# A change to a kernel

A Trainium2 kernel in raw Bass. Each change is traced through the code before it is run; then its result is given, and at the end why.

## The inputs

From the reference program:

~~~python
D_MODEL = 1024
BATCH = 1
SEQ = 128
DEPTH = 2
DEC_BATCH = 1
DEC_SEQ = 1024
PAST_LEN = 128
GRID_W = 64
EPS = 1e-6
CHUNK = 64
Q_BLOCK = 128
MLA_HEADS = 4
Q_LORA = 256
KV_LORA = 128
NOPE_DIM = 64
ROPE_DIM = 32
MLA_V_DIM = 64
ROPE_BASE = 10000.0
MLA_SCALE = (NOPE_DIM + ROPE_DIM) ** -0.5
GLA_HEADS = 4
GLA_DK = 64
GLA_DV = 64
GLA_GATE_RANK = 16
GLA_TAU = 16.0
GDN_HEADS = 8
GDN_DK = 64
GDN_DV = 64
CONV_W = 3
N_EXPERTS = 16
EXPERT_FF = 1024
EC_CAPACITY = 2
MLA_W = MLA_HEADS * MLA_V_DIM
GLA_QK = GLA_HEADS * GLA_DK
GLA_W = GLA_HEADS * GLA_DV
GDN_QK = GDN_HEADS * GDN_DK
GDN_W = GDN_HEADS * GDN_DV
MIX_W = MLA_W + GLA_W + GDN_W
IN_SIZES = (Q_LORA, KV_LORA, ROPE_DIM,
            GLA_QK, GLA_QK, GLA_W, 2 * GLA_GATE_RANK, GLA_W,
            GDN_QK, GDN_QK, GDN_W, GDN_W, 2 * GDN_HEADS, 2 * GDN_HEADS)
IN_DIM = sum(IN_SIZES)
kernel_name = 'hybrid_mla_gla_gdn_ec_flow_step'
~~~

The reference program's inputs, by name, type and shape:

~~~text
x_prompt: float32 [1, 128, 1024]
x_sample: float32 [1, 1024, 1024]
cache_ckv: float32 [1, 2, 128, 128]
cache_krope: float32 [1, 2, 128, 32]
state_gla: float32 [1, 2, 2, 4, 64, 64]
state_gdn: float32 [1, 2, 2, 8, 64, 64]
c: float32 [1, 1024]
c_ctx: float32 [1024]
w_in: float32 [2, 1024, 3552]
mla_q_norm: float32 [2, 256]
mla_wq_b: float32 [2, 256, 384]
mla_kv_norm: float32 [2, 128]
mla_wkv_b: float32 [2, 128, 512]
gla_wg: float32 [2, 2, 16, 256]
gla_bg: float32 [2, 2, 256]
gla_out_norm: float32 [2, 64]
gdn_conv: float32 [2, 3, 1536]
gdn_a_log: float32 [2, 2, 8]
gdn_dt_bias: float32 [2, 2, 8]
gdn_out_norm: float32 [2, 64]
w_out: float32 [2, 1024, 1024]
w_mod: float32 [2, 1024, 6144]
b_mod: float32 [2, 6144]
sandwich_norms: float32 [2, 4, 1024]
w_router: float32 [2, 1024, 16]
w_e1: float32 [2, 16, 1024, 1024]
w_e3: float32 [2, 16, 1024, 1024]
w_e2: float32 [2, 16, 1024, 1024]
~~~

## The kernel

This version passes the check below. Parts that the changes do not touch are left out, as marked.

~~~python
from contextlib import ExitStack, contextmanager
import numpy as np
import concourse.bass as bass
from concourse import mybir
F32 = mybir.dt.float32
I32 = mybir.dt.int32
U32 = mybir.dt.uint32
ALU = mybir.AluOpType
ACT = mybir.ActivationFunctionType
AX = mybir.AxisListType
P = 128
D = 1024
KD = D // P
# ... lines 14 to 17 left out
ROWS = SEQ + DEC
TILES = ROWS // P
EPS = 1e-6
GRID_W = 64
H_MLA, NOPE, ROPE, VD = 4, 64, 32, 64
QL, KVL = 256, 128
# ... lines 24 to 26 left out
H_GLA, GK = 4, 64
# ... lines 28 to 30 left out
GQ = H_GLA * GK
DQ = H_GDN * GK
IN_DIM = 3552
C_QLAT, C_KVLAT, C_KROPE = 0, 256, 384
C_GQ, C_GK, C_GV, C_GLR, C_GZ = 416, 672, 928, 1184, 1216
C_DQ, C_DK, C_DV, C_DZ, C_DB, C_DA = 1472, 1984, 2496, 3008, 3520, 3536
E_N = 16
# ... lines 38 to 41 left out
CAP = CAP_S + CAP_P
# ... lines 43 to 53 left out
    def restart(self):
        self.count = 0
# ... lines 56 to 58 left out
    def sb(self, name, shape, dt=F32):
        return self.ctx.enter_context(self.nc.sbuf_tensor(f"{self.name}_{name}", shape, dt))
    def ps(self, name, shape, dt=F32):
        return self.ctx.enter_context(self.nc.psum_tensor(f"{self.name}_{name}", shape, dt))
    def sem(self, name):
        s = self.ctx.enter_context(self.nc.semaphore(f"{self.name}_{name}"))
        self.sems.append(s)
        if not name.endswith("_steps"):
            self.shared(len(self.sems)).sem_inc(s, 1)
        return s
# ... lines 69 to 76 left out
        st = Stage(nc, name, ctx)
# ... lines 78 to 91 left out
        loaded, zeroed, stored = st.sem("loaded"), st.sem("zeroed"), st.sem("stored")
        with st.block() as block:
            @block.vector
            def _(dve):
                dve.memset(B.zero[:], 0.0).then_inc(zeroed, 1)
                dve.memset(B.ones[:], 1.0).then_inc(zeroed, 1)
                dve.memset(B.eps[:], EPS).then_inc(zeroed, 1)
# ... lines 99 to 111 left out
COLS = [[(C_KVLAT, 160), (C_GLR, 32), (C_DB, 32)], [(C_DQ, 512)], [(C_DK, 512)], [(C_DV, 512)], [(C_GQ, 512)],
        [(C_GV, 256), (C_GZ, 256)], [(C_DZ, 512)], [(C_QLAT, 256)]]
WIDE = 4 * 512
def proj_row(t):
    return 1 if isinstance(t, int) and t == 0 else t * P + 2
# ... lines 117 to 125 left out
def front(nc, T, B, l):
# ... lines 127 to 129 left out
    GB, GL = 2 * H_GDN, 2 * GQ
# ... lines 131 to 140 left out
    with stage(nc, "front") as st:
# ... lines 142 to 147 left out
        row, bias = st.sb("row", [P, 512]), st.sb("bias", [P, 512])
        colT, gainT = st.sb("colT", [P, 2, 4, KD]), st.sb("gainT", [P, 2, KD])
        ss = st.sb("ss", [P, TILES])
# ... lines 151 to 154 left out
        wkv, bg, gain = st.sb("wkv", [P, 512]), st.sb("bg", [P, GL]), st.sb("gain", [P, KVL])
# ... lines 156 to 159 left out
        gates, alog, dt = st.sb("gates", [P, TILES, 2 * GB]), st.sb("alog", [P, GB]), st.sb("dt", [P, GB])
        eb, ab = st.sb("eb", [P, 2, TILES, GB]), st.sb("ab", [P, TILES, GB])
        acc, macc = st.ps("acc", [P, 2, 512]), st.ps("macc", [P, 512])
        tr = st.ps("tr", [P, 5, 512])
# ... lines 164 to 167 left out
        xhat = flat(keysT)[:, 0:3 * D].rearrange("p (s d) -> p s d", s=3)
        sq = flat(values)[:, 0:2 * D].rearrange("p (s d) -> p s d", s=2)
        ksq = flat(values)[:, 0:TILES * KVL].rearrange("p (t c) -> p t c", t=TILES)
        turned = tr[:, 0:4, :].rearrange("p (s b) (k c) -> p s (b k) c", s=2, c=P)
# ... lines 172 to 180 left out
        w_in, w_used = ([st.sem(f"{x}{s}") for s in range(2)] for x in ("w_in", "w_used"))
        mw_in, mw_used = [st.sem(f"mw_in{s}") for s in range(4)], st.sem("mw_used")
        stored, t_in, y_out = [st.sem(f"stored{i}") for i in range(3)], [st.sem(f"t_in{i}") for i in range(2)], [st.sem(f"y_out{i}") for i in range(2)]
        wc_in, la_out, side_out = [st.sem(f"wc_in{i}") for i in range(2)], [st.sem(f"la_out{i}") for i in range(2)], st.sem("side_out")
        exp_done, silu_done, mod_done, row_done, rs_done, xhat_done, tr_done, xm_done, prod_done, evicted = (st.sem(x) for x in (
            "exp_done", "silu_done", "mod_done", "row_done", "rs_done", "xhat_done", "tr_done", "xm_done", "prod_done", "evicted"))
# ... lines 187 to 192 left out
        asem, dsem, psem = st.sem("act_steps"), st.sem("dve_steps"), st.sem("pool_steps")
        with st.block() as block:
            @block.sync
            def _(sp):
# ... lines 197 to 251 left out
                def store_conv(i):
# ... lines 253 to 257 left out
                    dst = T["qkv"][3 * g * P:(3 * g + 3) * P, p * 512:(p + 1) * 512].rearrange("(t p) c -> p t c", p=P)
# ... lines 259 to 327 left out
            def _(pe):
                def turn(t):
                    pe.wait_ge(xhat_done, t + 2)
                    if t >= 2:
                        pe.wait_ge(xm_done, KD * (t - 1) + 1)
                    for k in range(KD):
                        mm = pe.transpose(turned[:, t % 2, k, :], xhat[:, t % 3, k * P:(k + 1) * P], B.ident)
                    mm.then_inc(tr_done, 1)
# ... lines 336 to 350 left out
                def unit(n, t):
                    U = n * TILES + t
                    size = sum(c for _, c in COLS[n])
# ... lines 354 to 396 left out
                turn(0)
                turn(1)
# ... lines 399 to 401 left out
                for t in range(TILES):
                    unit(0, t)
                    if t + 2 < TILES:
                        turn(t + 2)
# ... lines 406 to 412 left out
            @block.gpsimd
            def _(pool):
                own, step = psem, Steps()
                def conv(i):
# ... lines 417 to 420 left out
                    pool.wait_ge(t_in[s], taps_ready(i))
# ... lines 422 to 424 left out
                    pool.tensor_tensor(x[:, 0], x[:, 0], x[:, 2], ALU.add).then_inc(mixed, 1)
                for i in range(9):
                    conv(i)
            @block.scalar
            def _(act):
                own, step = asem, Steps()
                win = T["w_in"][l].rearrange("(k p) n -> p k n", p=P)
                def evict(n, t):
                    U = n * TILES + t
                    size = sum(c for _, c in COLS[n])
                    act.wait_ge(prod_done, U + 2)
                    if n == 0:
                        act.activation(c0[:, t, :], acc[:, U % 2, 0:size], ACT.Copy).then_inc(evicted, 1)
                    else:
                        v = U - TILES
# ... lines 440 to 446 stand in the diff
                            act.dma_start(T["proj"][r:r + P, at:at + k], out[:, b, c:c + k]).then_inc(stored[b], 16)
                            c += k
                    if t == TILES - 1 and n + 2 < len(COLS):
                        c = 0
                        for at, k in COLS[n + 2]:
                            act.dma_start(w[:, n % 2, :, c:c + k], win[:, :, at:at + k]).then_inc(w_in[n % 2], 16)
                            c += k
                act.wait_ge(cond_in, 33)
                act.activation(e[:], cond[:], ACT.Exp, scale=-1.0).then_inc(exp_done, 1)
                for t in range(TILES):
                    if t >= 2:
                        act.wait_ge(own, t - 1)
                    act.activation(sq[:, t % 2], B.x[:, t, :], ACT.Square, accum_out=ss[:, t:t + 1]).then_inc(own, step())
                act.wait_ge(own, step.n)
                act.activation(ss[:], ss[:], ACT.Ln, bias=B.eps[:, 0:1], scale=1.0 / D).then_inc(own, step())
                act.wait_ge(own, step.n)
                act.activation(ss[:], ss[:], ACT.Exp, scale=-0.5).then_inc(rs_done, 1)
                act.wait_ge(const_in, 16 * 8 + 1)
                act.activation(alog[:], alog[:], ACT.Exp).then_inc(own, step())
                for t in range(TILES):
                    evict(0, t)
                    act.wait_ge(evicted, t + 2)
                    act.activation(ksq[:, t, :], kin[:, t, :], ACT.Square, accum_out=krs[:, t:t + 1]).then_inc(own, step())
                act.wait_ge(own, step.n)
                act.activation(krs[:], krs[:], ACT.Ln, bias=B.eps[:, 0:1], scale=1.0 / KVL).then_inc(own, step())
                act.wait_ge(own, step.n)
                act.activation(krs[:], krs[:], ACT.Exp, scale=-0.5).then_inc(krs_done, 1)
                act.activation(eb[:, 0], ba[:, :, 0:GB], ACT.Exp, scale=-1.0).then_inc(e_done, 1)
                act.wait_ge(ba_done, 2)
                act.activation(eb[:, 1], ab[:], ACT.Exp, scale=-1.0).then_inc(e_done, 1)
                act.wait_ge(e_done, 3)
                act.activation(eb[:, 1], eb[:, 1], ACT.Ln, bias=B.ones[:, 0:1]).then_inc(ln_done, 1)
                def la_logs(t):
                    act.wait_ge(logit_v, t + 2)
                    act.activation(absl[:], absl[:], ACT.Exp, scale=-1.0).then_inc(own, step())
                    act.wait_ge(own, step.n)
                    act.activation(absl[:], absl[:], ACT.Ln, bias=B.ones[:, 0:1]).then_inc(labs_a, 1)
                def conv_silu(i):
                    x = taps[:, i % 2]
                    act.wait_ge(conv_done, i + 2)
                    if i >= 6:
                        act.activation(x[:, 1], x[:, 1], ACT.Silu).then_inc(sq_done, 1)
# ... lines 489 to 510 left out
            def _(dve):
# ... lines 512 to 519 left out
                def normalise(t):
                    if t == 0:
                        dve.wait_ge(rs_done, 2)
                    if t >= 3:
                        dve.wait_ge(tr_done, t - 3 + 2)
                    dve.tensor_scalar(xhat[:, t % 3], B.x[:, t, :], ss[:, t:t + 1], None, ALU.mult).then_inc(xhat_done, 1)
                def modulate(t):
                    c = 0 if t == 0 else 1
                    dve.wait_ge(tr_done, t + 2)
                    for k in range(KD):
                        dve.tensor_scalar(xmT[:, k, t * P:(t + 1) * P], turned[:, t % 2, k, :], B.scale[:, c, 0, k:k + 1],
                                          B.shift[:, c, 0, k:k + 1], ALU.mult, ALU.add).then_inc(xm_done, 1)
# ... lines 532 to 563 left out
                scaled = krs[:].unsqueeze(2).to_broadcast([P, TILES, KVL])
# ... lines 565 to 635 left out
                def head_norms(i):
                    x = taps[:, i % 2]
                    dve.wait_ge(sq_done, i + 2)
                    dve.tensor_reduce(hss[:], x[:, 0].rearrange("p t (h e) -> p (t h) e", e=GK), AX.X, ALU.add).then_inc(hss_done, 1)
                    dve.wait_ge(hrs_done, i + 2)
                    if i < 3:
                        dve.tensor_scalar(hss[:], hss[:], float(GK) ** -0.5, None, ALU.mult).then_inc(own, step())
                        dve.wait_ge(own, step.n)
                    y = x[:, 1].rearrange("p t (h e) -> p (t h) e", e=GK)
                    dve.tensor_tensor(y, y, hss[:].unsqueeze(2).to_broadcast([P, 3 * H_GDN, GK]), ALU.mult).then_inc(y_done, 1)
# ... lines 646 to 651 left out
CH = 64
GROUPS = 5
KEYS_W = 10 * P
def scan(nc, T, B, l):
    H, G, PR = H_GDN, H_GLA, H_GDN // 2
# ... lines 657 to 665 left out
    turn = {}
# ... lines 667 to 676 left out
    with stage(nc, "scan") as st:
# ... lines 678 to 691 left out
        RD = st.sb("RD", [P, 2, 4, 2, PR])
# ... lines 693 to 703 left out
        pA, pR, ring = st.ps("pA", [P, 4, 512]), st.ps("pR", [P, 2, 512]), st.ps("ring", [P, 2, 512])
# ... lines 705 to 718 left out
        gainT, ss = st.sb("gainT", [P, 2]), st.sb("ss", [P, TILES])
        mx, top, den, rden = (st.sb(x, [P, 2]) for x in ("mx", "top", "den", "rden"))
# ... lines 721 to 724 left out
        asem = st.sem("act_steps")
        dec = qk[:, :, 0:DQ]
        ident, cumB, strB, m64, dsel = B.ident, B.masks[:, 2, :], B.masks[:, 3, :], B.half_mask, B.dsel
        qk_in, gl_in, s_in = (st.sem(x) for x in ("qk_in", "gl_in", "s_in"))
        gate_in, v_in = ([st.sem(f"{x}{i}") for i in range(2)] for x in ("gate_in", "v_in"))
# ... lines 730 to 735 left out
        RD_v, P_v, TT_v, VN_v, t1_v, s_v, o_v, gq_v, gA_v, sg_v = (st.sem(x) for x in (
            "RD_v", "P_v", "TT_v", "VN_v", "t1_v", "s_v", "o_v", "gq_v", "gA_v", "sg_v"))
# ... lines 738 to 741 left out
        dsem = st.sem("dve_steps")
# ... lines 743 to 745 left out
        before, after = [quad(0), quad(3)], [quad(1), quad(2)]
# ... lines 747 to 750 left out
        with st.block() as block:
# ... lines 752 to 1200 left out
                def turned(g, i, which, made, done):
                    act.wait_ge(made, halves[g][i] + 2)
                    act.activation(kq[:, which, 8 * i:8 * i + 8, :].rearrange("p j c -> p (j c)"), two_banks(i), ACT.Copy).then_inc(done, 1)
# ... lines 1204 to 1417 left out
            def _(dve):
                own, step = dsem, Steps()
                def state_gates(g):
                    dve.wait_ge(gate_in[g % 2], 64 * (g // 2) + 65)
                    for d in range(2):
                        src = la[half(d), g % 2, 0:chunks[g] * H].rearrange("p (m r a) -> p a m r", r=PR, a=2)
                        for a in range(2):
                            ins = dve.tensor_copy(RD[half(d), a, 0:chunks[g], d, :], src[:, a])
# ... lines 1426 to 1624 left out
                        attend(at + 12)
                        gla_state(h, 0)
                        gla_state(h, 1)
                    block_out(g)
                    if g:
                        attend(at + 13)
                        attend(at + 14)
                    settle()
def mixer_output(nc, T, B, l):
    W3 = 768
    NH = W3 // GK
    with stage(nc, "mixer") as st:
        wout = st.sb("wout", [P, KD, D])
# ... lines 1638 to 1695 stand in the diff
                sp.dma_start(ygain[:], T["sandwich_norms"][l, 1].partition_broadcast(P)).then_inc(gate_in, 16)
# ... lines 1697 to 1887 stand in the diff
    PER_BANK = 512 // CAP
    with stage(nc, "ffn") as st:
        w1, w3, w2 = (st.sb(x, [P, RING, KD, P]) for x in ("w1", "w3", "w2"))
        xe, xp = st.sb("xe", [P, D]), st.sb("xp", [CAP_P, D])
        g_idx, s_idx = st.sb("g_idx", [P, 2], I32), st.sb("s_idx", [P, 2], I32)
        xT = st.sb("xT", [P, 2, KD, CAP])
        en = st.sb("en", [P, 2, CAP])
        hT = st.sb("hT", [P, 2, CAP])
        yT = st.sb("yT", [P, KD, CAP])
        ye, yp = st.sb("ye", [P, D]), st.sb("yp", [CAP_P, D])
        row = st.sb("row", [P, ROWS])
        junk = st.sb("junk", [P, DEC])
        counts = st.sb("counts", [P, TILES, 3])
# ... lines 1901 to 1904 left out
        token, gate = st.sb("token", [P, 2, E_N + 2]), st.sb("gate", [P, 2, E_N + 2])
        acc, hb = st.ps("acc", [P, 3, 512]), st.ps("hb", [P, 2, 512])
        tr, trp = st.ps("tr", [P, D]), st.ps("trp", [P, 512])
        slot_s, slot_p = trp[:, 0:2], trp[0:CAP_P, 2:4]
        w_in = [st.sem(f"w_in{i}") for i in range(RING)]
        w_used = [st.sem(f"w_used{i}") for i in range(RING)]
        idx_done, turned, xT_done, h_prod, silu_done, h_done, yT_done = (
            st.sem(x) for x in ("idx_done", "turned", "xT_done", "h_prod", "silu_done", "h_done", "yT_done"))
# ... lines 1913 to 1915 left out
        zeroed, cleared, dsem = st.sem("zeroed"), st.sem("cleared"), st.sem("dve_steps")
        gathered, scattered = B.gathered, B.scattered
        part = lambda c: acc[:, c // PER_BANK, (c % PER_BANK) * CAP:(c % PER_BANK + 1) * CAP]
        def turns(eng, body):
            body(0, 0, True)
            body(1, 1, False)
            with eng.Fori(1, E_N // 2) as i:
                for s in range(2):
                    body(i * 2 + s, s, False)
        with st.block() as block:
            @block.sync
            def _(sp):
                for e in range(2):
                    sp.wait_ge(ranked, e + 1)
                    sp.dma_start(row[:], T["affT"][e:e + 1, :].to_broadcast([P, ROWS])).then_inc(row_in, 16)
                def body(e, s, first):
                    for j in range(KF):
                        r = j % RING
                        c = slice(j * P, (j + 1) * P)
                        sp.wait_ge(w_used[r], e * PER + j // RING + 1)
                        sp.dma_start(w1[:, r], T["w_e1"][l, bass.ds(e, 1), :, c].rearrange("a (k p) n -> p (a k) n", p=P)).then_inc(w_in[r], 16)
                        sp.dma_start(w3[:, r], T["w_e3"][l, bass.ds(e, 1), :, c].rearrange("a (k p) n -> p (a k) n", p=P)).then_inc(w_in[r], 16)
                        sp.dma_start(w2[:, r].rearrange("p k n -> p (k n)"), T["w_e2"][l, bass.ds(e, 1), c, :].rearrange("a p n -> p (a n)")).then_inc(w_in[r], 16)
                        if j == 1:
                            sp.wait_ge(ranked, e + 3)
                            sp.dma_start(row[:], T["affT"][bass.ds(e + 2, 1), :].to_broadcast([P, ROWS])).then_inc(row_in, 16)
# ... lines 1942 to 1944 left out
            def _(pool):
# ... lines 1946 to 1961 left out
                def body(e, s, first):
                    pool.wait_ge(turned, e + 2)
                    pool.wait_ge(idx_done, e + 3)
                    pool.sem_inc(passed, 1)
                    gather()
                    if not first:
                        scatter(e - 1)
# ... lines 1969 to 1972 left out
            def _(pe):
                def turn_x(e):
                    pe.wait_ge(gathered, l * ((E_N + 1) * 32) + (e * 32 + 32))
                    for k in range(KD):
                        pe.transpose(tr[:, k * P:(k + 1) * P], xe[:, k * P:(k + 1) * P], B.ident)
                    for k in range(KD):
                        mm = pe.transpose(trp[:, k * CAP_P:(k + 1) * CAP_P], xp[:, k * P:(k + 1) * P], B.ident[0:CAP_P, 0:CAP_P])
                    mm.then_inc(turned, 1)
# ... lines 1981 to 1998 left out
                def body(e, s, first):
# ... lines 2000 to 2038 left out
            def _(act):
# ... lines 2040 to 2042 left out
                def body(e, s, first):
# ... lines 2044 to 2049 left out
                    for b in (1, 2):
                        n = min(PER_BANK, KD - b * PER_BANK)
                        ins = act.activation(yT[:, b * PER_BANK:b * PER_BANK + n, :].rearrange("p k n -> p (k n)"), acc[:, b, 0:n * CAP], ACT.Copy)
# ... lines 2053 to 2055 left out
            def _(dve):
# ... lines 2057 to 2093 left out
                def modulate(e, s):
                    dve.wait_ge(turned, e + 2)
                    for k in range(KD):
                        dve.tensor_scalar(xT[:, s, k, 0:CAP_S], tr[:, k * P:(k + 1) * P], B.scale[:, 1, 1, k:k + 1], B.shift[:, 1, 1, k:k + 1], ALU.mult, ALU.add).then_inc(own, step())
                    tp = trp[:, 0:KD * CAP_P].rearrange("p (k n) -> p k n", n=CAP_P)
                    sc, sh = (a[:, 0, 1, :].unsqueeze(2).to_broadcast([P, KD, CAP_P]) for a in (B.scale, B.shift))
                    dve.tensor_tensor(xT[:, s, :, CAP_S:], tp, sc, ALU.mult).then_inc(own, step())
                    dve.wait_ge(own, step.n)
                    dve.tensor_tensor(xT[:, s, :, CAP_S:], xT[:, s, :, CAP_S:], sh, ALU.add).then_inc(xT_done, 1)
# ... lines 2103 to 2121 left out
                def body(e, s, first):
# ... lines 2123 to 2154 left out
def expert_residual(nc, T, B, l):
    G = 3
    with stage(nc, "resid") as st:
        y = st.sb("y", [P, TILES, D])
        sq = st.sb("sq", [P, G, D])
        rs = st.sb("rs", [P, TILES])
        gate, ygain = st.sb("gate", [P, 2, D]), st.sb("ygain", [P, D])
        gate_in = st.sem("gate_in")
        y_in, rs_done = [st.sem(f"y_in{g}") for g in range(TILES // G)], st.sem("rs_done")
        asem, dsem = st.sem("act_steps"), st.sem("dve_steps")
        with st.block() as block:
            @block.sync
            def _(sp):
                for c in range(2):
                    sp.dma_start(gate[:, c, :], T["mod"][c, 5 * D:6 * D].partition_broadcast(P)).then_inc(gate_in, 16)
                sp.dma_start(ygain[:], T["sandwich_norms"][l, 3].partition_broadcast(P)).then_inc(gate_in, 16)
                for t in range(TILES):
                    sp.dma_start(y[:, t], T["moe"][t * P:(t + 1) * P, :]).then_inc(y_in[t // G], 16)
            @block.scalar
            def _(act):
                own, step = asem, Steps()
                for g in range(TILES // G):
                    r = rs[:, g * G:(g + 1) * G]
                    act.wait_ge(y_in[g], 16 * G + 1)
                    for j in range(G):
                        act.activation(sq[:, j], y[:, g * G + j], ACT.Square, accum_out=rs[:, g * G + j:g * G + j + 1]).then_inc(own, step())
                    act.wait_ge(own, step.n)
                    act.activation(r, r, ACT.Ln, bias=B.eps[:, 0:1], scale=1.0 / D).then_inc(own, step())
                    act.wait_ge(own, step.n)
                    act.activation(r, r, ACT.Exp, scale=-0.5).then_inc(rs_done, 1)
# ... lines 2185 to 2199 left out
        stored = st.sem("stored")
        with st.block() as block:
            @block.sync
            def _(sp):
                sp.dma_start(T["y_prompt"][0], B.x[:, 0, :]).then_inc(stored, 16)
                sp.dma_start(T["y_sample"][0].rearrange("(t p) d -> p t d", p=P), B.x[:, 1:TILES, :]).then_inc(stored, 16)
                sp.wait_ge(stored, 33)
# ... lines 2207 to 2217 left out
    row, col = (t // GRID_W).astype(np.float32), (t % GRID_W).astype(np.float32)
# ... lines 2219 to 2234 left out
def build(nc, T, last_stage=99):
    with ExitStack() as ctx:
        B = Buffers()
        sb = lambda n, s: ctx.enter_context(nc.sbuf_tensor(n, s, F32))
        B.gathered = ctx.enter_context(nc.semaphore("gathered"))
        B.scattered = ctx.enter_context(nc.semaphore("scattered"))
        B.x = sb("x_res", [P, TILES, D])
        B.masks = sb("masks_sb", [P, 4, P])
        B.ident = B.masks[:, 0, :]
        B.rope = sb("rope_sb", [P, TILES, 2, ROPE // 2])
        B.ids = sb("ids_sb", [P, TILES + P + 2 + CH])
        B.dsel = B.ids[:, TILES + P:TILES + P + 2]
        B.half_mask = B.ids[:, TILES + P + 2:]
        B.zero = sb("zero", [P, 32])
        B.ones = sb("ones", [P, P])
        B.eps = sb("eps", [P, 1])
        B.scale = sb("scale", [P, 2, 2, KD])
        B.shift = sb("shift", [P, 2, 2, KD])
        B.aff = sb("aff", [P, TILES, E_N + 2])
# ... lines 2254 to 2270 left out
    arrays, T = {}, {}
    for name, a in {**inputs, **host_constants()}.items():
        arrays[f"in_{name}"] = np.ascontiguousarray(a)
        T[name] = nc.dram_tensor(f"in_{name}", arrays[f"in_{name}"].shape, F32, kind="ExternalInput").ap()
    for name, shape in OUTS:
        T[name] = nc.dram_tensor(f"out_{name}", shape, F32, kind="ExternalOutput").ap()
    for name, shape in SCRATCH:
        T[name] = nc.dram_tensor(f"scratch_{name}", shape, F32, kind="Internal").ap()
# ... lines 2279 to 2281 left out
~~~

## The check

Each version is built for the chip and then run in the instruction-level simulator with its race detector on. The run must end, and the outputs must be finite and agree with the reference within bounds. A version can fail by a data race, a semaphore race, a deadlock, NaN or inf, wrong values, a read of memory that it has not written, or a refusal by the build. The simulator fills memory that was never written with NaN and refuses most reads of bytes that still belong to an earlier tile.

## Change 1, to the kernel above

~~~diff
--- before.py
+++ after.py
@@ -440,7 +440,13 @@
                         b = v % 3
                         if v >= 3:
                             act.wait_ge(stored[b], stored_by(v - 3))
-                        act.activation(out[:, b, 0:size], acc[:, U % 2, 0:size], ACT.Copy).then_inc(evicted, 1)
+                        gates = {C_GZ: 256, C_DZ: 0}.get(COLS[n][-1][0], size)
+                        if 0 < gates < size:
+                            act.activation(out[:, b, 0:gates], acc[:, U % 2, 0:gates], ACT.Copy)
+                        if gates < size:
+                            act.activation(out[:, b, gates:size], acc[:, U % 2, gates:size], ACT.Silu).then_inc(evicted, 1)
+                        else:
+                            act.activation(out[:, b, 0:size], acc[:, U % 2, 0:size], ACT.Copy).then_inc(evicted, 1)
                         act.wait_ge(evicted, U + 2)
                         r, c = proj_row(t), 0
                         for at, k in COLS[n]:
@@ -1638,58 +1644,48 @@
         wr = st.sb("wr", [P, KD, E_N])
         gain = st.sb("gain", [P, 2, GK])
         gate, ygain = st.sb("gate", [P, 2, D]), st.sb("ygain", [P, D])
-        o = st.sb("o", [P, D])
-        ob, z = st.sb("ob", [P, W3]), st.sb("z", [P, W3])
-        ss = st.sb("ss", [P, NH])
-        rs = st.sb("rs", [P, 2])
-        oT = st.sb("oT", [P, KD, P])
-        sq = st.sb("sq", [P, D])
+        o = st.sb("o", [P, 2, D])
+        ob, z = st.sb("ob", [P, 2, W3]), st.sb("z", [P, 2, W3])
+        ss = st.sb("ss", [P, 2, NH])
+        rs = st.sb("rs", [P, 2, 2])
+        oT, xT = st.sb("oT", [P, 2, KD, P]), st.sb("xT", [P, 2, KD, P])
+        sq = st.sb("sq", [P, 2, D])
         branch = st.sb("branch", [P, D])
         xhat = st.sb("xhat", [P, 2, D])
-        xT = st.sb("xT", [P, KD, P])
-        mx, den = st.sb("mx", [P, 1]), st.sb("den", [P, 1])
-        ex = st.sb("ex", [P, E_N])
-        af = st.sb("af", [P, E_N + 2])
+        mx, den = st.sb("mx", [P, 2]), st.sb("den", [P, 2])
+        ex = st.sb("ex", [P, 2, E_N])
+        af = st.sb("af", [P, 2, E_N + 2])
         affT = st.sb("affT", [E_N + 2, ROWS])
-        tr, acc, xtr = st.ps("tr", [P, KD, P]), st.ps("acc", [P, D]), st.ps("xtr", [P, KD, P])
+        acc, ring = st.ps("acc", [P, 2, D]), st.ps("ring", [P, 2, 4, P])
         lg, at = st.ps("lg", [P, 512]), st.ps("at", [P, 512])
-        w_in, t_in, zsilu_done, ss_done, rs_done, o_done, o_turned, oT_done, y_prod = (st.sem(x) for x in (
-            "w_in", "t_in", "zsilu_done", "ss_done", "rs_done", "o_done", "o_turned", "oT_done", "y_prod"))
-        yrs_done, branch_done, x_done, xrs_done, xhat_done, x_turned, xT_done, logits = (st.sem(x) for x in (
-            "yrs_done", "branch_done", "x_done", "xrs_done", "xhat_done", "x_turned", "xT_done", "logits"))
-        max_done, exp_done, aff_done, aff_turned, affT_done, all_stored = (st.sem(x) for x in (
-            "max_done", "exp_done", "aff_done", "aff_turned", "affT_done", "all_stored"))
-        stored = [st.sem("stored0"), st.sem("stored1")]
-        gate_in = st.sem("gate_in")
+        c_in, w_in, r_in, gate_in = (st.sem(x) for x in ("c_in", "w_in", "r_in", "gate_in"))
+        t_in, stored = ([st.sem(f"{x}{i}") for i in range(2)] for x in ("t_in", "stored"))
         x_in = [st.sem(f"x_in{g}") for g in range(3)]
-        asem, dsem = st.sem("act_steps"), st.sem("dve_steps")
-        def turns(eng, body):
-            body(0, 0)
-            body(1, 1)
-            with eng.Fori(1, (TILES - 3) // 2) as i:
-                for s in range(2):
-                    body(i * 2 + s, s)
-            for t in range(TILES - 3, TILES + 2):
-                body(t, t % 2)
-        def has(t, n=0):
-            return not isinstance(t, int) or 0 <= t + n < TILES
+        heads_v, heads_p, o_v, o_p, oT_a, y_p, y_a, y_r, acc_v, x_v, x_a, x_r = (st.sem(x) for x in (
+            "heads_v", "heads_p", "o_v", "o_p", "oT_a", "y_p", "y_a", "y_r", "acc_v", "x_v", "x_a", "x_r"))
+        xhat_v, x_p, xT_v, lg_p, mx_v, ex_a, af_v, at_p, at_v, all_stored = (st.sem(x) for x in (
+            "xhat_v", "x_p", "xT_v", "lg_p", "mx_v", "ex_a", "af_v", "at_p", "at_v", "all_stored"))
+        dsem, psem = st.sem("dve_steps"), st.sem("pool_steps")
+        power = st.sb("power", [P, NH])
+        def has(t):
+            return 0 <= t < TILES
         with st.block() as block:
             @block.sync
             def _(sp):
-                for dst, src in ((wout[:], T["w_out"][l].rearrange("(k p) n -> p k n", p=P)),
-                                 (wr[:], T["w_router"][l].rearrange("(k p) n -> p k n", p=P)),
-                                 (gain[:, 0, :], T["gla_out_norm"][l].partition_broadcast(P)),
-                                 (gain[:, 1, :], T["gdn_out_norm"][l].partition_broadcast(P))):
-                    sp.dma_start(dst, src).then_inc(w_in, 16)
                 def load(t):
-                    row = t * P if isinstance(t, int) else sp.snap(t * P)
-                    prow = proj_row(t) if isinstance(t, int) else sp.snap(t * P + 2)
-                    R, Q = bass.ds(row, P), bass.ds(prow, P)
-                    sp.wait_ge(o_turned, t + 1)
-                    for dst, src in ((o[:, 0:256], T["mla_out"][R, :]), (o[:, 256:], T["scan_f"][R, :]), (ob[:], T["scan_b"][R, :]),
-                                     (z[:, 0:GQ], T["proj"][Q, C_GZ:C_DQ]), (z[:, GQ:], T["proj"][Q, C_DZ:C_DB])):
-                        sp.dma_start(dst, src).then_inc(t_in, 16)
+                    s, r = t % 2, t * P
+                    q = proj_row(t)
+                    if t >= 2:
+                        sp.wait_ge(o_p, 2 * (t - 2) + 3)
+                    for dst, src in ((o[:, s, 0:256], T["mla_out"][r:r + P, :]), (o[:, s, 256:], T["scan_f"][r:r + P, :]), (ob[:, s], T["scan_b"][r:r + P, :]),
+                                     (z[:, s, 0:GQ], T["proj"][q:q + P, C_GZ:C_DQ]), (z[:, s, GQ:], T["proj"][q:q + P, C_DZ:C_DB])):
+                        sp.dma_start(dst, src).then_inc(t_in[s], 16)
                 load(0)
+                sp.dma_start(gain[:, 0, :], T["gla_out_norm"][l].partition_broadcast(P)).then_inc(c_in, 16)
+                sp.dma_start(gain[:, 1, :], T["gdn_out_norm"][l].partition_broadcast(P)).then_inc(c_in, 16)
+                wo = T["w_out"][l].rearrange("(k p) n -> p k n", p=P)
+                for k in range(0, KD, 2):
+                    sp.dma_start(wout[:, k:k + 2], wo[:, k:k + 2]).then_inc(w_in, 16)
                 load(1)
                 for c in range(2):
                     sp.dma_start(gate[:, c, :], T["mod"][c, 2 * D:3 * D].partition_broadcast(P)).then_inc(gate_in, 16)
@@ -1697,191 +1693,206 @@
                 xs = T["xs"].rearrange("(t p) d -> p t d", p=P)
                 for g in range(3):
                     sp.dma_start(B.x[:, 3 * g:3 * g + 3, :], xs[:, 3 * g:3 * g + 3, :]).then_inc(x_in[g], 16)
-                def body(t, s):
-                    if not has(t):
-                        return
-                    row = t * P if isinstance(t, int) else sp.snap(t * P)
-                    if has(t, 2):
-                        load(t + 2)
-                    sp.wait_ge(xhat_done, t + 2)
-                    sp.dma_start(T["xhat"][bass.ds(row, P), :], xhat[:, s]).then_inc(stored[s], 16)
-                turns(sp, body)
-                sp.wait_ge(affT_done, TILES + 1)
+                sp.dma_start(wr[:], T["w_router"][l].rearrange("(k p) n -> p k n", p=P)).then_inc(r_in, 16)
+                for t in range(-2, TILES):
+                    if t >= 0:
+                        sp.wait_ge(xhat_v, t + 2)
+                        sp.dma_start(T["xhat"][t * P:(t + 1) * P, :], xhat[:, t % 2]).then_inc(stored[t % 2], 16)
+                    if 2 <= t + 4 < TILES:
+                        load(t + 4)
+                sp.wait_ge(at_v, TILES + 1)
                 sp.dma_start(T["affT"], affT[:]).then_inc(all_stored, 16)
                 sp.wait_ge(all_stored, 17)
                 for s in range(2):
                     sp.wait_ge(stored[s], 16 * ((TILES + 1 - s) // 2) + 1)
+            @block.gpsimd
+            def _(pool):
+                own, step = psem, Steps()
+                pool.memset(power[:], -0.5).then_inc(own, step())
+                def head_scales(t):
+                    if has(t):
+                        pool.wait_ge(heads_v, t + 2)
+                        r = ss[:, t % 2]
+                        pool.tensor_scalar(r, r, GK * EPS, None, ALU.add).then_inc(own, step())
+                        pool.wait_ge(own, step.n)
+                        pool.tensor_tensor(r, r, power[:], ALU.pow).then_inc(heads_p, 1)
+                def row_scale(t, i, done, scaled):
+                    if has(t):
+                        pool.wait_ge(done, t + 2)
+                        r = rs[:, t % 2, i:i + 1]
+                        pool.tensor_scalar(r, r, D * EPS, None, ALU.add).then_inc(own, step())
+                        pool.wait_ge(own, step.n)
+                        pool.tensor_tensor(r, r, power[:, 0:1], ALU.pow).then_inc(scaled, 1)
+                for t in range(-3, TILES):
+                    row_scale(t, 0, y_a, y_r)
+                    row_scale(t, 1, x_a, x_r)
+                    head_scales(t + 3)
             @block.scalar
             def _(act):
-                own, step = asem, Steps()
-                def gates(t):
-                    act.wait_ge(t_in, t * 80 + 81)
-                    act.activation(z[:], z[:], ACT.Silu).then_inc(zsilu_done, 1)
-                def head_logs(t):
-                    act.wait_ge(ss_done, t + 2)
-                    act.activation(ss[:], ss[:], ACT.Ln, bias=B.eps[:, 0:1], scale=1.0 / GK).then_inc(own, step())
-                def head_scales():
-                    act.activation(ss[:], ss[:], ACT.Exp, scale=-0.5).then_inc(rs_done, 1)
-                def turned(t):
-                    act.wait_ge(o_turned, t + 2)
-                    act.wait_ge(y_prod, t + 1)
-                    act.activation(oT[:], tr[:], ACT.Copy).then_inc(oT_done, 1)
-                for t in range(2):
-                    gates(t)
-                    head_logs(t)
-                    act.wait_ge(own, step.n)
-                    head_scales()
-                    if t == 0:
-                        turned(0)
-                act.sem_clear(own)
-                step.restart()
-                def body(t, s):
+                for t in range(-3, TILES + 2):
+                    s = t % 2
                     if has(t):
-                        act.wait_ge(y_prod, t + 2)
-                        act.activation(sq[:], acc[:], ACT.Square, accum_out=rs[:, 0:1]).then_inc(own, step())
-                        act.wait_ge(own, step.n)
-                        act.activation(rs[:, 0:1], rs[:, 0:1], ACT.Ln, bias=B.eps[:, 0:1], scale=1.0 / D).then_inc(own, step())
-                        act.wait_ge(own, step.n)
-                        act.activation(rs[:, 0:1], rs[:, 0:1], ACT.Exp, scale=-0.5).then_inc(yrs_done, 1)
-                    if has(t, 1):
-                        turned(t + 1)
-                    if has(t, 2):
-                        gates(t + 2)
-                    if has(t):
-                        act.wait_ge(x_done, t + 2)
-                        act.activation(sq[:], B.x[:, t, :], ACT.Square, accum_out=rs[:, 1:2]).then_inc(own, step())
-                        act.wait_ge(own, step.n)
-                        act.activation(rs[:, 1:2], rs[:, 1:2], ACT.Ln, bias=B.eps[:, 0:1], scale=1.0 / D).then_inc(own, step())
-                        if has(t, 2):
-                            head_logs(t + 2)
-                        act.wait_ge(own, step.n)
-                        act.activation(rs[:, 1:2], rs[:, 1:2], ACT.Exp, scale=-0.5).then_inc(xrs_done, 1)
-                        if has(t, 2):
-                            head_scales()
-                    if has(t, -1):
-                        act.wait_ge(max_done, t + 1)
-                        act.activation(ex[:], lg[:, 0:E_N], ACT.Exp, bias=mx[:, 0:1], accum_out=den[:]).then_inc(exp_done, 1)
-                    if has(t):
-                        act.sem_clear(own)
-                        step.restart()
-                turns(act, body)
+                        act.wait_ge(y_p, t + 2)
+                        act.activation(sq[:, 0], acc[:, s], ACT.Square, accum_out=rs[:, s, 0:1]).then_inc(y_a, 1)
+                        act.wait_ge(x_v, t + 2)
+                        act.activation(sq[:, 1], B.x[:, t, :], ACT.Square, accum_out=rs[:, s, 1:2]).then_inc(x_a, 1)
+                    if has(t - 2):
+                        act.wait_ge(mx_v, t - 2 + 2)
+                        act.activation(ex[:, s], lg[:, 0:E_N], ACT.Exp, bias=mx[:, s:s + 1], accum_out=den[:, s:s + 1]).then_inc(ex_a, 1)
+                    if has(t + 3):
+                        if t + 3 >= 2:
+                            act.wait_ge(y_p, t + 1 + 2)
+                        for i in range(2):
+                            act.wait_ge(o_p, 2 * (t + 3) + i + 2)
+                            act.activation(oT[:, 1 - s, 4 * i:4 * i + 4], ring[:, i], ACT.Copy).then_inc(oT_a, 1)
             @block.tensor
             def _(pe):
-                pe.wait_ge(w_in, 65)
-                def turn(t):
-                    pe.wait_ge(o_done, t + 2)
-                    pe.wait_ge(oT_done, t + 1)
-                    for k in range(KD):
-                        mm = pe.transpose(tr[:, k, :], o[:, k * P:(k + 1) * P], B.ident)
-                    mm.then_inc(o_turned, 1)
+                def turn_o(t):
+                    pe.wait_ge(o_v, t + 2)
+                    for i in range(2):
+                        if 1 <= t < 3:
+                            pe.wait_ge(oT_a, 2 * t + i)
+                        elif t:
+                            pe.wait_ge(xT_v, 2 * (t - 3) + i + 2)
+                        for k in range(4):
+                            c = (4 * i + k) * P
+                            mm = pe.transpose(ring[:, i, k, :], o[:, t % 2, c:c + P], B.ident)
+                        mm.then_inc(o_p, 1)
+                def turn_x(t):
+                    pe.wait_ge(xhat_v, t + 2)
+                    for i in range(2):
+                        if t + 2 < TILES:
+                            pe.wait_ge(oT_a, 2 * (t + 2) + i + 2)
+                        else:
+                            pe.wait_ge(xT_v, 2 * (t - 1) + i + 2)
+                        for k in range(4):
+                            c = (4 * i + k) * P
+                            mm = pe.transpose(ring[:, i, k, :], xhat[:, t % 2, c:c + P], B.ident)
+                        mm.then_inc(x_p, 1)
                 def project(t):
-                    pe.wait_ge(oT_done, t + 2)
-                    pe.wait_ge(branch_done, t + 1)
+                    pe.wait_ge(oT_a, 2 * t + 3)
+                    if t == 0:
+                        pe.wait_ge(w_in, 65)
+                    if t >= 2:
+                        pe.wait_ge(acc_v, t)
                     for n in range(2):
                         for k in range(KD):
-                            mm = pe.matmul(acc[:, n * 512:(n + 1) * 512], oT[:, k, :], wout[:, k, n * 512:(n + 1) * 512], start=k == 0, stop=k == KD - 1)
-                    mm.then_inc(y_prod, 1)
-                turn(0)
-                project(0)
-                turn(1)
-                def body(t, s):
-                    if has(t, -1):
-                        pe.wait_ge(xhat_done, t + 1)
-                        for k in range(KD):
-                            mm = pe.transpose(xtr[:, k, :], xhat[:, 1 - s, k * P:(k + 1) * P], B.ident)
-                        mm.then_inc(x_turned, 1)
-                        pe.wait_ge(xT_done, t + 1)
-                        for k in range(KD):
-                            mm = pe.matmul(lg[:, 0:E_N], xT[:, k, :], wr[:, k, :], start=k == 0, stop=k == KD - 1)
-                        mm.then_inc(logits, 1)
-                    if has(t, 1):
+                            mm = pe.matmul(acc[:, t % 2, n * 512:(n + 1) * 512], oT[:, t % 2, k, :], wout[:, k, n * 512:(n + 1) * 512], start=k == 0, stop=k == KD - 1)
+                    mm.then_inc(y_p, 1)
+                def route(t):
+                    if t == 0:
+                        pe.wait_ge(r_in, 17)
+                    pe.wait_ge(xT_v, 2 * t + 3)
+                    pe.wait_ge(ex_a, t + 1)
+                    for k in range(KD):
+                        mm = pe.matmul(lg[:, 0:E_N], xT[:, t % 2, k, :], wr[:, k, :], start=k == 0, stop=k == KD - 1)
+                    mm.then_inc(lg_p, 1)
+                def turn_affinity(t):
+                    pe.wait_ge(af_v, t + 2)
+                    pe.wait_ge(at_v, t + 1)
+                    pe.transpose(at[0:E_N + 2, 0:P], af[:, t % 2], B.ident).then_inc(at_p, 1)
+                for t in range(-3, TILES + 3):
+                    if has(t + 1):
                         project(t + 1)
-                    if has(t, 2):
-                        turn(t + 2)
-                    if has(t, -1):
-                        pe.wait_ge(aff_done, t + 1)
-                        pe.wait_ge(affT_done, t)
-                        pe.transpose(at[0:E_N + 2, 0:P], af[:], B.ident).then_inc(aff_turned, 1)
-                turns(pe, body)
+                    if has(t):
+                        turn_x(t)
+                    if has(t - 1):
+                        route(t - 1)
+                    if has(t + 3):
+                        turn_o(t + 3)
+                    if has(t - 3):
+                        turn_affinity(t - 3)
             @block.vector
             def _(dve):
                 own, step = dsem, Steps()
                 dve.memset(af[:], 0.0).then_inc(own, step())
-                dve.wait_ge(w_in, 65)
                 def head_sums(t):
-                    m = o[:, 256:]
-                    dve.wait_ge(t_in, t * 80 + 81)
-                    dve.tensor_tensor(m, m, ob[:], ALU.add).then_inc(own, step())
-                    dve.wait_ge(own, step.n)
-                    dve.tensor_tensor(ob[:], m, m, ALU.mult).then_inc(own, step())
-                    dve.wait_ge(own, step.n)
-                    dve.tensor_reduce(ss[:], ob[:].rearrange("p (h e) -> p h e", e=GK), AX.X, ALU.add).then_inc(ss_done, 1)
+                    s = t % 2
+                    m = o[:, s, 256:]
+                    dve.wait_ge(t_in[s], 80 * (t // 2) + 81)
+                    dve.tensor_tensor(m, m, ob[:, s], ALU.add).then_inc(own, step())
+                    dve.wait_ge(own, step.n)
+                    dve.tensor_tensor(ob[:, s], m, m, ALU.mult).then_inc(own, step())
+                    dve.wait_ge(own, step.n)
+                    dve.tensor_reduce(ss[:, s], ob[:, s].rearrange("p (h e) -> p h e", e=GK), AX.X, ALU.add).then_inc(heads_v, 1)
+                    dve.tensor_tensor(m, m, z[:, s], ALU.mult).then_inc(own, step())
                 def head_norms(t):
-                    m = o[:, 256:]
-                    mh = m.rearrange("p (h e) -> p h e", e=GK)
-                    dve.wait_ge(zsilu_done, t + 2)
-                    dve.tensor_tensor(m, m, z[:], ALU.mult).then_inc(own, step())
+                    s = t % 2
+                    mh = o[:, s, 256:].rearrange("p (h e) -> p h e", e=GK)
                     dve.wait_ge(own, step.n)
                     dve.tensor_tensor(mh[:, 0:H_GLA], mh[:, 0:H_GLA], gain[:, 0:1, :].to_broadcast([P, H_GLA, GK]), ALU.mult).then_inc(own, step())
                     dve.tensor_tensor(mh[:, H_GLA:], mh[:, H_GLA:], gain[:, 1:2, :].to_broadcast([P, H_GDN, GK]), ALU.mult).then_inc(own, step())
                     dve.wait_ge(own, step.n)
-                    dve.wait_ge(rs_done, t + 2)
-                    dve.tensor_tensor(mh, mh, ss[:].unsqueeze(2).to_broadcast([P, NH, GK]), ALU.mult).then_inc(o_done, 1)
-                for t in range(2):
-                    head_sums(t)
-                    head_norms(t)
-                dve.wait_ge(gate_in, 49)
-                for c in range(2):
-                    dve.tensor_tensor(gate[:, c, :], gate[:, c, :], ygain[:], ALU.mult).then_inc(own, step())
-                for g in range(3):
-                    dve.wait_ge(x_in[g], 17)
-                dve.wait_ge(own, step.n)
-                dve.sem_clear(own)
-                step.restart()
-                def tile_scale(t):
-                    return 0 if isinstance(t, int) and t == 0 else 1
-                def body(t, s):
-                    if has(t, -2):
-                        dve.wait_ge(aff_turned, t)
-                        dve.tensor_copy(affT[:, bass.ds((t - 2) * P, P)], at[0:E_N + 2, 0:P]).then_inc(affT_done, 1)
-                    if has(t, -1):
-                        c = tile_scale(t - 1) if isinstance(t, int) else 1
-                        dve.wait_ge(x_turned, t + 1)
-                        for k in range(KD):
-                            dve.tensor_scalar(xT[:, k, :], xtr[:, k, :], B.scale[:, c, 1, k:k + 1], B.shift[:, c, 1, k:k + 1], ALU.mult, ALU.add).then_inc(own, step())
+                    dve.wait_ge(heads_p, t + 2)
+                    dve.tensor_tensor(mh, mh, ss[:, s].unsqueeze(2).to_broadcast([P, NH, GK]), ALU.mult).then_inc(o_v, 1)
+                def modulate(t):
+                    c = 0 if t == 0 else 1
+                    if t >= 2:
+                        dve.wait_ge(lg_p, t - 2 + 2)
+                    for i in range(2):
+                        dve.wait_ge(x_p, 2 * t + i + 2)
+                        for k in range(4 * i, 4 * i + 4):
+                            ins = dve.tensor_scalar(xT[:, t % 2, k, :], ring[:, i, k % 4, :], B.scale[:, c, 1, k:k + 1], B.shift[:, c, 1, k:k + 1], ALU.mult, ALU.add)
+                        ins.then_inc(xT_v, 1)
+                def residual(t):
+                    s = t % 2
+                    if t == 0:
+                        dve.wait_ge(gate_in, 49)
+                        for c in range(2):
+                            dve.scalar_tensor_tensor(gate[:, c, :], gate[:, c, :], float(D) ** 0.5, ygain[:], ALU.mult, ALU.mult).then_inc(own, step())
                         dve.wait_ge(own, step.n)
-                        dve.sem_inc(xT_done, 1)
+                    if t % 3 == 0:
+                        dve.wait_ge(x_in[t // 3], 17)
+                    dve.wait_ge(y_r, t + 2)
+                    if t:
+                        dve.wait_ge(x_v, t + 1)
+                    dve.scalar_tensor_tensor(branch[:], acc[:, s], rs[:, s, 0:1], gate[:, 1 if t else 0, :], ALU.mult, ALU.mult).then_inc(acc_v, 1)
+                    dve.wait_ge(acc_v, t + 2)
+                    dve.tensor_tensor(B.x[:, t, :], B.x[:, t, :], branch[:], ALU.add).then_inc(x_v, 1)
+                def normalise(t):
+                    s = t % 2
+                    dve.wait_ge(x_r, t + 2)
+                    if t >= 2:
+                        dve.wait_ge(stored[s], 16 * (t // 2) + 1)
+                        dve.wait_ge(x_p, 2 * (t - 2) + 3)
+                    dve.tensor_scalar(xhat[:, s], B.x[:, t, :], rs[:, s, 1:2], float(D) ** 0.5, ALU.mult, ALU.mult).then_inc(xhat_v, 1)
+                def largest(t):
+                    s = t % 2
+                    dve.wait_ge(lg_p, t + 2)
+                    dve.tensor_reduce(mx[:, s:s + 1], lg[:, 0:E_N], AX.X, ALU.max).then_inc(own, step())
+                    dve.wait_ge(own, step.n)
+                    dve.tensor_scalar(mx[:, s:s + 1], mx[:, s:s + 1], -1.0, None, ALU.mult).then_inc(mx_v, 1)
+                def affinity(t):
+                    s = t % 2
+                    dve.wait_ge(ex_a, t + 2)
+                    dve.reciprocal(den[:, s:s + 1], den[:, s:s + 1]).then_inc(own, step())
+                    if t >= 2:
+                        dve.wait_ge(at_p, t - 2 + 2)
+                    dve.wait_ge(own, step.n)
+                    dve.tensor_scalar(af[:, s, 0:E_N], ex[:, s], den[:, s:s + 1], None, ALU.mult).then_inc(af_v, 1)
+                    dve.wait_ge(af_v, t + 2)
+                    dve.tensor_copy(B.aff[:, t, :], af[:, s]).then_inc(own, step())
+                for t in range(-3, TILES + 4):
+                    if has(t - 1):
+                        modulate(t - 1)
                     if has(t):
-                        dve.wait_ge(yrs_done, t + 2)
-                        dve.scalar_tensor_tensor(branch[:], acc[:], rs[:, 0:1], gate[:, tile_scale(t), :], ALU.mult, ALU.mult).then_inc(branch_done, 1)
-                        dve.wait_ge(branch_done, t + 2)
-                        dve.tensor_tensor(B.x[:, t, :], B.x[:, t, :], branch[:], ALU.add).then_inc(x_done, 1)
-                    if has(t, 2):
-                        head_sums(t + 2)
-                    if has(t, -1):
-                        dve.wait_ge(logits, t + 1)
-                        dve.tensor_reduce(mx[:], lg[:, 0:E_N], AX.X, ALU.max).then_inc(own, step())
-                        dve.wait_ge(own, step.n)
-                        dve.tensor_scalar(mx[:], mx[:], -1.0, None, ALU.mult).then_inc(max_done, 1)
+                        residual(t)
+                    if t == -3:
+                        dve.wait_ge(c_in, 33)
+                        dve.tensor_scalar(gain[:], gain[:], float(GK) ** 0.5, None, ALU.mult).then_inc(own, step())
+                    if has(t + 3):
+                        head_sums(t + 3)
                     if has(t):
-                        dve.wait_ge(xrs_done, t + 2)
-                        dve.wait_ge(stored[s], (t // 2) * 16 + 1 if isinstance(t, int) else t * 8 + (1 - 8 * s))
-                        dve.tensor_scalar(xhat[:, s], B.x[:, t, :], rs[:, 1:2], None, ALU.mult).then_inc(xhat_done, 1)
-                    if has(t, 2):
-                        head_norms(t + 2)
-                    if has(t, -1):
-                        dve.wait_ge(exp_done, t + 1)
-                        dve.reciprocal(den[:], den[:]).then_inc(own, step())
-                        dve.wait_ge(own, step.n)
-                        dve.tensor_scalar(af[:, 0:E_N], ex[:], den[:, 0:1], None, ALU.mult).then_inc(own, step())
-                        dve.wait_ge(own, step.n)
-                        dve.sem_inc(aff_done, 1)
-                        dve.tensor_copy(B.aff[:, t - 1, :], af[:]).then_inc(own, step())
-                    if has(t, -1) or has(t, 2):
-                        dve.wait_ge(own, step.n)
-                        dve.sem_clear(own)
-                        step.restart()
-                turns(dve, body)
+                        normalise(t)
+                    if has(t + 3):
+                        head_norms(t + 3)
+                    if has(t - 2):
+                        largest(t - 2)
+                    if has(t - 2):
+                        affinity(t - 2)
+                    if has(t - 3):
+                        dve.wait_ge(at_p, t - 3 + 2)
+                        dve.tensor_copy(affT[:, (t - 3) * P:(t - 2) * P], at[0:E_N + 2, 0:P]).then_inc(at_v, 1)
 def experts(nc, T, B, l):
     RING = 4
     PER = KF // RING
~~~

### Trace

1. Hunks in order.
 - `evict` in front: a new local `gates`. Columns C_GZ and C_DZ leave `acc` through Silu, into `out[:, b]`, with one `evicted` increment.
 - Mixer buffers: `o`, `ob`, `z`, `ss`, `rs`, `oT`, `xT`, `sq`, `mx`, `den`, `ex`, `af` gain a slot dimension; PSUM becomes `acc` [P,2,D], `ring` [P,2,4,P], `lg`, `at`; new semaphores and `power`.
 - sync: fully unrolled loads, stores and `load(t + 4)`.
 - gpsimd: new block, with add and pow on `ss` and `rs`.
 - scalar, tensor and vector: new skewed loops over t from -3.

2. Evict. For n=5, `COLS[n][-1][0]` is C_GZ, so gates=256 and size=512: Copy on 0:256, Silu on 256:512. For n=6 gates=0, so only Silu runs on 0:512. Other n give gates=size and take the old Copy. Does the uncounted Copy escape the store's wait? The Trainium skill's PSUM page calls the ScalarE queue strict FIFO, and the Silu behind it carries `evicted`, once per unit as before. The local `gates` hides the outer tensor only inside `evict`, whose printed lines do not use that tensor. The mixer now multiplies by `z` directly, and `z` loads exactly these columns.

3. Space. PSUM: `acc` 8 KiB is 4 banks, `ring` 4 KiB is 2, `lg` 1, `at` 1, total 8 of 8. Each ring half is 4*128*4 = 2048 bytes, one bank. Mixer SBUF is about 106 KiB plus about 41 KiB printed persistent buffers, far below 208 KiB.

4. Arithmetic. `ss` becomes (sum + 64·EPS)^-0.5, which is rsqrt(mean+EPS)/8, and `gain` is scaled by 8. `rs` becomes (sum + 1024·EPS)^-0.5; `gate` and `xhat` take D^0.5. These agree. `power` is memset with an own step, and the wait on `step.n` before each pow covers it. The pool operands are all in SBUF. Whether pow is accepted there the Trainium skill does not say.

5. Ring order on the tensor engine. Iteration t issues `project(t + 1)`, `turn_x(t)`, `route(t - 1)`, `turn_o(t + 3)`, `turn_affinity(t - 3)`. Occupants run o0, o1, o2, x0, o3, x1, o4, x2, o5, x3, o6, and so on, ending x6, x7, x8. Semaphores not ending in `_steps` start at 1.
 - o1, half 0 waits `oT_a` ≥ 2, the value after o0's half 0 leaves.
 - x0, half 0 waits `oT_a` ≥ 6, after o2 half 0.
 - o3, half 0 waits `xT_v` ≥ 2, after x0 half 0 is modulated.
 - x7 waits `xT_v` ≥ 14, after x6 half 0.
 The data ordering on the ring is exact, so no overwrite happens.

6. Other slots. `project(T)` waits `acc_v` ≥ T, which residual(T-2) gives, itself behind `y_r` and so behind the Square read. `oT` slot: T=2 waits `y_p` ≥ 2, after project(0). `load(2)` waits `o_p` ≥ 3, both halves of o0; DVE's reads of `ob` and `z` precede `o_v`. `t_in[0]` for tile 2 is 80+81=161, two loads plus the base. `normalise(2)` waits `stored[0]` ≥ 17 and `x_p` ≥ 3. For `sq[:, 0]` at t+1, the scalar engine has already passed `x_v` ≥ t+2, which descends from `y_a` of t.

7. Can the skewed loops block one another? Iteration 0: DVE runs residual(0), head_sums(3), normalise(0), head_norms(3). `load(3)` was issued at sync t=-1, so it does not depend on `xhat_v`. PE runs project(1), turn_x(0), then `turn_o(3)` stops at `xT_v` ≥ 2. modulate(0) is in DVE iteration 1, and DVE iteration 0 ends with no wait on PE's remainder, as `has(t - 2)` and `has(t - 3)` are false. DVE moves on and frees it.

8. Iteration 2. DVE: modulate(1), residual(2), head_sums(5), normalise(2), head_norms(5), largest(0) waiting `lg_p` ≥ 2. `route(0)` sits in PE iteration 1 before turn_o(4). turn_o(4) needs modulate(1), at the start of DVE iteration 2, already passed. affinity(0) waits `ex_a` ≥ 2, which scalar gives at t=2, before its oT copies. PE iteration 2 stops in turn_o(5) at `xT_v` ≥ 6, pending modulate(2). DVE reaches iteration 3, since `has(-1)` is false.

9. Iteration 3 is the first in which `has(t - 3)` holds. DVE starts with modulate(2): `xT_v` goes to 1 + 6 = 7, freeing turn_o(5). It then runs residual(3), head_sums(6), normalise(3), head_norms(6), largest(1), affinity(1). largest(1) needs route(1), in PE iteration 2 before turn_o(5). affinity(1) needs `ex_a` ≥ 3, from scalar at t=3 ahead of its ring copies. DVE then meets `dve.wait_ge(at_p, t - 3 + 2)`, that is `at_p` ≥ 2. `at_p` stands at 1, and only `turn_affinity(0)` raises it.

10. Where is turn_affinity(0)? In PE iteration 3, after `turn_o(t + 3)` = turn_o(6). PE runs project(4), turn_x(3) and route(2), then turn_o(6) takes the `elif t` branch: `pe.wait_ge(xT_v, 2 * (t - 3) + i + 2)` = 8 for i=0. The value is 7. The eighth comes from modulate(3), first half, which `if has(t - 1)` places in DVE iteration 4, behind the `at_p` wait. So DVE waits for PE's turn_affinity(0), PE waits for DVE's modulate(3), and neither can pass.

11. Does another engine break the cycle? `xT_v` is raised only in `modulate` and `at_p` only in `turn_affinity`. Each engine executes its own stream's waits in order; the TensorE reorder window only pulls LDWEIGHTS ahead, not a transpose past a wait. The initial increment is one per semaphore and is already counted. The af side is satisfied: af_v is 3 by then, and `at_v` ≥ 1 holds. Only the position behind turn_o(6) blocks it.

12. Forecast. The ring, slot counts and arithmetic hold, and pow on the pool is a lesser doubt. The cycle between `at_p` ≥ 2 and `xT_v` ≥ 8 at iteration 3 of the mixer is independent of timing. The version should stop there in the first layer, with the tensor and vector engines waiting for each other.

Verdict before the run: it deadlocks (chance of passing: 3 in 100).

### Result

The version deadlocked.

~~~text
DeadlockException: Deadlock detected!
simulate(): machine quiescent with 42 timeline(s) still parked — deadlock:
  core 0 I-11057: parked on SemWait { wait: SyncWait { sync_type: semaphore, id: 154, ant_name: Some("mixer_xhat_v"), wait_mode: sem_ge_imm, wait_value: Some(6), wait_reg: None }, receive_overhead_ns: 0 }
  core 0 I-11141: parked on SemWait { wait: SyncWait { sync_type: semaphore, id: 160, ant_name: Some("mixer_y_a"), wait_mode: sem_ge_imm, wait_value: Some(6), wait_reg: None }, receive_overhead_ns: 35 }
  core 0 I-11240: parked on SemWait { wait: SyncWait { sync_type: semaphore, id: 163, ant_name: Some("mixer_o_p"), wait_mode: sem_ge_imm, wait_value: Some(14), wait_reg: None }, receive_overhead_ns: 8 }
[cut]
~~~

## Trying a fix

Steps 9 and 10 found this: with `turn_affinity(0)` queued behind `turn_o(6)`, the vector engine's `at_p` wait blocks `modulate(3)`. `mixer_o_p` ≥ 14 is scalar waiting for half 0 of o6; `mixer_xhat_v` ≥ 6 and `mixer_y_a` ≥ 6 are sync and gpsimd stalled at tile 4.

~~~diff
--- before.py
+++ after.py
@@ -1799,8 +1799,8 @@
                     if has(t - 1):
                         route(t - 1)
+                    if has(t - 3):
+                        turn_affinity(t - 3)
                     if has(t + 3):
                         turn_o(t + 3)
-                    if has(t - 3):
-                        turn_affinity(t - 3)
             @block.vector
             def _(dve):
~~~

At iteration 3 `turn_affinity(0)` now needs only `af_v` ≥ 2 and `at_v` ≥ 1, both met in vector iteration 2 or earlier. `at_p` reaches 2, and `modulate(3)` follows. Later, `turn_affinity(t - 3)` needs only vector iteration t - 1, which does not need `turn_o(t + 3)`. Ring order and all counts stay, and no space is added. The remaining risk is a race or wrong value in the later tiles, which the stop hid. Chance of passing: 85 in 100.

The patched version passed the check.

The patched version passes, so the run, not made on a chip, bears out the cause and the forecast; it shows no race or wrong value in the later tiles. The swap cures the fault: the same transposes run and the ring order stays. `turn_o(t + 3)` now stands behind the affinity waits. Moving the vector engine's `affT` copy behind the next `modulate` is another place to mend, untested.

## Why change 1 failed

The rule that decides comes from the code: each stream meets its waits in program order, so an increment issued behind a wait cannot serve an engine that must pass first to release that wait. Before the change, `turn(t + 2)` waited for `o_done` and `oT_done`, never for a modulation in the vector engine's next iteration, because `tr` and `xtr` were separate. A chip would hang too (not run), since the Trainium skill's page on debugging hangs lists unsatisfiable semaphore waits as a cause.

The trace in hindsight. Steps 9 and 10 decided it, and recounted, both hold. The doubt in step 4 about pow on the pool is settled for the build and the simulator by the patched version, which keeps those lines; the chip is not run. Step 2 stayed within the printed lines about uses of `gates`. The ring order of step 5 is unchanged in the patched version.

To carry over. When a skewed software pipeline places several tiles' work in one iteration, check for each wait that the producer of the awaited increment is not issued behind a wait whose own increment comes only after the first wait in the waiting engine's stream. That increment may lie in the same iteration or a later one, and the cycle may pass through further engines. Begin at the first iteration in which every stage is active, and check the first and last iterations too, where the waits differ.
